# A change to a kernel

A Trainium2 kernel in raw Bass for eight cores. Each change is traced through the code before it is run; then its result is given, and at the end why.

## The inputs

From the reference program:

~~~python
D_MODEL = 1024
BATCH = 8
SEQ = 2048
DEPTH = 1
CHUNK = 64
Q_BLOCK = 128
N_MEM = 256
N_DIFF_HEADS = 4
DIFF_V_DIM = D_MODEL // 2 // N_DIFF_HEADS
DIFF_QK_DIM = DIFF_V_DIM // 2
N_FOX_HEADS = 4
FOX_HEAD_DIM = D_MODEL // 2 // N_FOX_HEADS
N_CROSS_HEADS = 4
CROSS_HEAD_DIM = D_MODEL // N_CROSS_HEADS
N_BUCKETS = 32
MAX_DISTANCE = 128
N_GROUPS = 4
EXPERTS_PER_GROUP = 4
N_EXPERTS = N_GROUPS * EXPERTS_PER_GROUP
TOP_K_IN_GROUP = 2
D_EXPERT = D_MODEL // 2
FORGET_BIAS_INIT = 2.0
EPS = 1e-6
NEG_INF = -1e30
DIFF_WIDTH = N_DIFF_HEADS * DIFF_V_DIM
FOX_WIDTH = N_FOX_HEADS * FOX_HEAD_DIM
MIX_WIDTH = DIFF_WIDTH + FOX_WIDTH
COL_SIZES = [
    N_DIFF_HEADS * 2 * DIFF_QK_DIM,
    N_DIFF_HEADS * 2 * DIFF_QK_DIM,
    DIFF_WIDTH,
    FOX_WIDTH,
    FOX_WIDTH,
    FOX_WIDTH,
    N_FOX_HEADS,
]
IN_COLS = sum(COL_SIZES)
SPLITS = [int(v) for v in np.cumsum(COL_SIZES)[:-1]]
def setup_inputs(seed: int = 0) -> dict:
    key = jax.random.key(seed)
    ks = iter(jax.random.split(key, 48))
    L, D = DEPTH, D_MODEL
    def nrm(shape, scale):
        return scale * jax.random.normal(next(ks), shape, jnp.float32)
    def gain(shape):
        return 1.0 + nrm(shape, 0.02)
    return {
        "x": nrm((BATCH, SEQ, D), 1.0),
        "mem": nrm((BATCH, N_MEM, D), 1.0),
        "rel_bias": nrm((N_BUCKETS, N_DIFF_HEADS), 0.5),
        "norm_mix_g": gain((L, D)),
        "w_in": nrm((L, D, IN_COLS), D ** -0.5),
        "b_forget": FORGET_BIAS_INIT + nrm((L, N_FOX_HEADS), 0.1),
        "diff_q_norm_g": gain((L, DIFF_QK_DIM)),
        "diff_k_norm_g": gain((L, DIFF_QK_DIM)),
        "diff_lambda_q1": nrm((L, DIFF_QK_DIM), 0.1),
        "diff_lambda_k1": nrm((L, DIFF_QK_DIM), 0.1),
        "diff_lambda_q2": nrm((L, DIFF_QK_DIM), 0.1),
        "diff_lambda_k2": nrm((L, DIFF_QK_DIM), 0.1),
        "diff_subln_g": gain((L, DIFF_V_DIM)),
        "fox_q_norm_g": gain((L, FOX_HEAD_DIM)),
        "fox_k_norm_g": gain((L, FOX_HEAD_DIM)),
        "fox_out_norm_g": gain((L, FOX_HEAD_DIM)),
        "w_out": nrm((L, MIX_WIDTH, D), MIX_WIDTH ** -0.5),
        "norm_cross_g": gain((L, D)),
        "norm_mem_g": gain((L, D)),
        "w_cq": nrm((L, D, D), D ** -0.5),
        "w_ckv": nrm((L, D, 2 * D), D ** -0.5),
        "cross_q_norm_g": gain((L, CROSS_HEAD_DIM)),
        "cross_k_norm_g": gain((L, CROSS_HEAD_DIM)),
        "w_co": nrm((L, D, D), D ** -0.5),
        "norm_ffn_g": gain((L, D)),
        "w_group_router": nrm((L, D, N_GROUPS), D ** -0.5),
        "b_group_router": nrm((L, N_GROUPS), 0.01),
        "w_expert_router": nrm((L, D, N_EXPERTS), D ** -0.5),
        "b_expert_router": nrm((L, N_EXPERTS), 0.01),
        "w_exp_gate": nrm((L, N_EXPERTS, D, D_EXPERT), D ** -0.5),
        "w_exp_up": nrm((L, N_EXPERTS, D, D_EXPERT), D ** -0.5),
        "w_exp_down": nrm((L, N_EXPERTS, D_EXPERT, D), D_EXPERT ** -0.5),
    }
~~~

## The kernel

This version passes the check below. Parts that the changes do not touch are left out, as marked.

~~~python
import math
from contextlib import ExitStack
import numpy as np
import concourse.bass as bass
import concourse.mybir as mybir
from concourse.bass_utils import run_bass_kernel_spmd
F32 = mybir.dt.float32
BF16 = mybir.dt.bfloat16
AF = mybir.ActivationFunctionType
ALU = mybir.AluOpType
AX = mybir.AxisListType
S = 2048
D = 1024
NT = 16
# ... lines 15 to 24 left out
    def at(self, *event, by=1):
        self.count += by
        self.table[event] = self.count
        return self.sem
    def no(self, *event):
        if self.counted is None:
            return 0
        return self.counted[self.name][event]
    def all(self):
        if self.counted is None:
            return 0
        return max(self.counted[self.name].values())
# ... lines 37 to 40 left out
    def wait_ge(self, signal, value):
        if value > self.passed.get(signal.name, 0):
            self.passed[signal.name] = value
            self.e.wait_ge(signal.sem, value)
def _t5_bucket_np(rel):
# ... lines 46 to 49 left out
    nf = np.maximum(n, 1).astype(np.float32)
    large = max_exact + (np.log(nf / np.float32(max_exact)) / np.float32(math.log(128 / max_exact))
                         * np.float32(nb - max_exact)).astype(np.int32)
    large = np.minimum(large, nb - 1)
    return ret + np.where(n < max_exact, n, large)
B_ID, B_BLK, B_ONE, B_STRI, B_IOTA, B_MF, B_MD = (128 * i for i in range(7))
F_TRI, F_ONE = 0, 128
P_PP, P_LAM, P_BF, P_RT, P_C15, P_GAIN, P_RB = 0, 10, 266, 270, 290, 294, 550
# ... lines 58 to 65 stand in the diff
    ones = np.ones((128, 128), dtype=np.float32)
    half = np.concatenate([(p == f), ((p // 64) == (f // 64)), ones, (p < f), f * ones, np.where(p <= f, 0.0, NEG),
                           np.where((p >= 64) & (f < 64), NEG, 0.0)], axis=1).astype(np.float32)
    full = np.concatenate([(p <= f), ones], axis=1).astype(np.float32)
    line = np.zeros((32, 384), dtype=np.float32)
    line[_t5_bucket_np((127 - np.arange(384)).astype(np.int32)), np.arange(384)] = 1.0
    return half, full, line
def _make_route_consts():
# ... lines 74 to 82 stand in the diff
    c[:, R_P + 1:R_P + 2] = p + 1
    return c
def moe_tiles():
    return [(slot * PER + pos, slot) for pos in range(PER) for slot in range(NSLOT) if slot * PER + pos < NTILE - 1]
# ... lines 87 to 94 left out
def start_walk():
# ... lines 96 to 108 left out
    def values(k):
        return [("mV", k, 0), ("mV", k, 1)]
    chunks = sum([head(f) for f in range(12)], []) + memory(0) + head(12) + head(13) + memory(1) + head(14) + values(0) + head(15) + values(1)
    after = {2: [("gate", 1)], 4: [("biasT",)], 8: [("split",)], 12: [("turnk", 0)], 14: [("turnk", 1)], 16: [("turnq", 0)], 18: [("turnq", 1)]}
    last = None
    for n, st in enumerate(chunks):
# ... lines 115 to 117 left out
        last = st if st[0] != "mV" else None
# ... lines 119 to 143 left out
def query_walk():
    walk = []
    for n in range(NT + 6):
        if n < NT:
            walk.append(("res", n, 0))
        late = n >= NT
# ... lines 150 to 174 left out
def build_program(counted=None):
    nc = bass.Bass("TRN2", target_bir_lowering=False)
    def din(name, shape):
        return nc.dram_tensor(name, list(shape), F32, kind="ExternalInput").ap()
# ... lines 179 to 191 left out
    full_d = din("full", [128, 256])
    line_d = din("line", [32, 384])
    par_d = din("par", [128, P_W])
    rcst_d = din("rcst", [128, R_W])
# ... lines 196 to 212 stand in the diff
    hss = sb("hss", [128, 16])
    fl = sb("fl", [128, 16, 4])
    cumL = sb("cumL", [128, 16, 4])
    wrt = sb("wrt", [128, 8, 20], BF16)
    wfb = sb("wfb", [128, 32], BF16)
# ... lines 218 to 224 stand in the diff
    bta = sb("bt", [128, 2048], BF16)
    eta = sb("et", [128, 4096], BF16)
    aux = sb("aux", [128, 8192], BF16)
    kTc = sb("kTc", [128, 4, 2, 256], BF16)
    vc = sb("vc", [128, 2, 4, 256], BF16)
# ... lines 230 to 235 stand in the diff
    pp = par[:, P_PP:P_PP + 10]
    lamw = par[:, P_LAM:P_LAM + 256].rearrange("p (k n) -> p k n", n=64)
    gfree = [par[:, P_GAIN + 128 * i:P_GAIN + 128 * (i + 1)] for i in range(2)]
# ... lines 239 to 258 left out
    rbB = rsa[0:32, 0:512].rearrange("p (h n) -> p h n", n=128)
# ... lines 260 to 263 left out
    xres = big[:, 0:32768].bitcast(F32).rearrange("p (t n) -> p t n", n=D)
# ... lines 265 to 269 left out
    line_ps = [ps[2][:, 0:384], ps[3][:, 0:384], ps[5][:, 0:384], ps[4][:, 128:512]]
# ... lines 271 to 282 left out
    yb = [h2flat[:, 12288:14336].bitcast(F32), h2flat[:, 14336:16384].bitcast(F32), kflat.bitcast(F32)]
    NY = len(yb)
    xrow = [aux[:, 1024 * i:1024 * (i + 1)] for i in range(4)]
    hrow = ET + [vflat[:, 0:1024], vflat[:, 1024:2048]]
# ... lines 287 to 292 stand in the diff
    M12 = kflat.bitcast(F32)[:, 0:512].rearrange("p (k t e) -> p k t e", k=2, t=16)
    prod = kflat.bitcast(F32)[:, 512:1024]
    maskb = vflat[:, 0:272]
    cmpb = vflat.bitcast(F32)[:, 256:1024]
    RT = rsb[0]
    RU = rsb[1]
    B1 = mflat[:, 12288:16384].rearrange("p (i b) -> p i b", b=128)
    V1 = h2flat[:, 12288:12288 + 3072].rearrange("p (i a) -> p i a", a=2 * NTILE)
    A1 = bta[:, 0:1536].rearrange("p (i a) -> p i a", a=NTILE)
    signals = []
    def signal(name):
        s = Signal(nc, name, counted)
        signals.append(s)
        return s
    got_half = signal("got_half")
    got_full = signal("got_full")
    got_par = signal("got_par")
    got_rcst = signal("got_rcst")
# ... lines 311 to 361 left out
    route_v = signal("route_v")
    route_a = signal("route_a")
# ... lines 364 to 377 left out
    tail_added = signal("tail_added")
# ... lines 379 to 387 left out
    row_stored = [signal(f"row_stored{i}") for i in range(4)]
    got_gu = [signal(f"got_gu{i}") for i in range(4)]
# ... lines 390 to 395 stand in the diff
    p_use = numbered(start, ("V", "A", "mA", "mV"))
    p_back = {k: st for st, k in p_use.items()}
    q_use = numbered(start, ("A", "mA"))
# ... lines 399 to 416 left out
    def norm_src(stage, t):
        return xst[norm_no[stage, t] % 4] if stage < 2 else xres[:, t, :]
    def heads(p):
        return PAIRS[p] if p < FOX else PAIRS[p][:1]
    out_third = [2, 0]
    tiles = moe_tiles()
# ... lines 423 to 431 stand in the diff
    ed, same = RU[:, 176:176 + NTILE], RU[:, 224:224 + NTILE]
    empty, where = RU[:, 272:272 + NTILE], RU[:, 320:320 + NTILE]
    tileb, rowb = RU[:, 416:432].bitcast(BF16), RU[:, 432:448].bitcast(BF16)
    def sp_program(sp):
        e = sp.e
        def load_rows(stage, t):
# ... lines 438 to 441 left out
            e.dma_start(out=xst[n % 4], in_=src[t * 128:(t + 1) * 128, :]).then_inc(got_x[n % 4].at(stage, t, by=16), 16)
# ... lines 443 to 450 left out
        e.dma_start(out=bt_d.rearrange("(p r) -> p r", r=1536), in_=btl.rearrange("p h v -> p (h v)")).then_inc(line_stored.at(by=16), 16)
# ... lines 452 to 454 left out
        for h in range(4):
            e.dma_start(out=BTf[:, h, :],
                        in_=bt_d[127:127 + 128 * 1535].rearrange("(p r) -> p r", r=1535)[:, 384 * h:384 * h + 256]).then_inc(got_bias.at(h, by=16), 16)
# ... lines 458 to 464 stand in the diff
        for p in range(6):
            sp.wait_ge(score_mm, score_mm.no(p, len(STEPS) - 1))
            if p == 5:
                load_gain(3)
            for H in heads(p):
                for t in (H, H + 8):
                    e.dma_start(out=xres[:, t, :], in_=x_d[t * 128:(t + 1) * 128, :]).then_inc(got_xres[t].at(by=16), 16)
        for t in range(NT):
            sp.wait_ge(row_scaled, row_scaled.no(3, t))
            e.dma_start(out=h_d[t * 128:(t + 1) * 128, :], in_=xrow[t % 4]).then_inc(row_stored[t % 4].at(t, by=16), 16)
# ... lines 475 to 481 stand in the diff
        def load_f(f):
            if f >= 12:
                po.wait_ge(proj_mm, proj_mm.no("A", f - 12, 3))
            e.dma_start(out=wslot[f % 12], in_=wqk_d[f]).then_inc(got_f[f % 12].at(f, by=16), 16)
        def load_third(k, src, what):
            e.dma_start(out=wring[k], in_=src).then_inc(got_third[k].at(*what, by=16), 16)
        def convert(n):
            ex, k = divmod(n, 3)
            dst = wgu_d[ex * 128:(ex + 1) * 128, k * 4096:(k + 1) * 4096] if k < 2 else wdn_d[ex * 128:(ex + 1) * 128, :]
            e.dma_start(out=dst, in_=w_exp_d[ex][:, k * 4096:(k + 1) * 4096]).then_inc(converted.at(n, by=16), 16)
        e.dma_start(out=half[:], in_=half_d[:, :]).then_inc(got_half.at(by=16), 16)
# ... lines 493 to 534 left out
        for st in walk:
            if st[0] == "AV":
                pace = st
            elif st[0] == "convert":
                po.wait_ge(value_mm, value_mm.no(pace[1], pace[2]))
                convert(st[1])
                if pace[1] == FOX and got_cq[2].count == 0:
                    for h in range(2, 4):
                        e.dma_start(out=wcq[h], in_=w_cq_d[h]).then_inc(got_cq[h].at(by=16), 16)
        for st in qwalk:
            if st[0] == "res":
                pace = st
            elif st[0] == "convert":
                po.wait_ge(res_mm, res_mm.no(0, pace[1], pace[2]))
                convert(st[1])
        po.wait_ge(res_mm, res_mm.no(0, NT - 1, 1))
        for hf in range(2):
# ... lines 552 to 558 stand in the diff
                                 bounds_check=last_weight, oob_is_err=False).then_inc(got_gu[slot].at(i, by=16), 16)
        def load_dn(i):
            a, slot = tiles[i]
            e.indirect_dma_start(out=wdn[slot], out_offset=None, in_=wdn_d, in_offset=bass.IndirectOffsetOnAxis(ap=idxw[:, a:a + 1], axis=0),
                                 bounds_check=last_weight, oob_is_err=False).then_inc(got_dn[slot].at(i, by=16), 16)
        def gather(i):
            a, _ = tiles[i]
            if i >= NH:
                po.wait_ge(rows_turned, rows_turned.no(i - NH))
            e.indirect_dma_start(out=hrow[i % NH], out_offset=None, in_=h_d, in_offset=bass.IndirectOffsetOnAxis(ap=idxt[:, a:a + 1], axis=0),
                                 bounds_check=last_token, oob_is_err=False).then_inc(got_rows[i % NH].at(i, by=16), 16)
        po.wait_ge(row_turned, row_turned.all())
        po.wait_ge(row_ss, row_ss.all())
        for k in range(4):
            e.memset(hrow[k], 0.0).then_inc(rows_zeroed.at(k), 1)
        po.wait_ge(converted, converted.all())
        po.wait_ge(res_mm, res_mm.all())
        for k in range(4):
            po.wait_ge(row_stored[k], row_stored[k].all())
        po.wait_ge(route_mm, route_mm.all())
        po.wait_ge(route_v, route_v.no("idxw"))
# ... lines 580 to 586 stand in the diff
        load_dn(1)
        load_gu(2)
        for k in (4, 5):
            e.memset(hrow[k], 0.0).then_inc(rows_zeroed.at(k), 1)
        load_dn(2)
        po.wait_ge(rows_zeroed, rows_zeroed.all())
# ... lines 593 to 596 left out
        for i, (a, slot) in enumerate(tiles):
            if i >= 1 and i - 1 + NH < n_sent:
                gather(i - 1 + NH)
            if i + NSLOT < n_sent:
                po.wait_ge(gu_mm, gu_mm.no(i, 1))
                load_gu(i + NSLOT)
# ... lines 603 to 608 stand in the diff
        for t in range(NT):
# ... lines 610 to 618 stand in the diff
            n = norm_no[stage, t]
            b = n % 2
            pe.wait_ge(row_scaled, row_scaled.no(stage, t))
# ... lines 622 to 641 left out
        for st in start:
            if st[0] == "row":
                turn(st[1], st[2])
            elif st[0] == "bias":
# ... lines 646 to 652 stand in the diff
                pe.wait_ge(got_wf, got_wf.all())
                pe.wait_ge(col_stored, col_stored.no(0, t))
                for c in range(8):
# ... lines 656 to 738 left out
        for st in walk:
            if st[0] == "S":
# ... lines 741 to 748 left out
                dst = psS[k % 2]
                keys, cols = slice(j * 128, (j + 1) * 128), slice(i0 * 128, i0 * 128 + ncol)
                if p >= FOX:
                    near = max(0, min(nb, 2 - (i0 - j)))
                    for c in range(2):
                        rows = slice(64 * c, 64 * c + 64)
# ... lines 755 to 882 left out
        pe.wait_ge(route_v, route_v.no("mask"))
        e.matmul(ps[1][:, 0:272], lhsT=stri, rhs=maskb, start=True, stop=False)
        for t in range(NT):
# ... lines 886 to 892 stand in the diff
                pe.wait_ge(route_v, route_v.no("B", 1))
            i = e.matmul(ps[2][:, 0:2 * NTILE], lhsT=B1[:, k, :], rhs=V1[:, k, :], start=(k == 0), stop=(k == 31))
# ... lines 895 to 904 left out
        for i in range(n_sent + 1):
            if i < n_sent:
                a, slot = tiles[i]
# ... lines 908 to 927 left out
            if i >= 1:
                slot = tiles[i - 1][1]
# ... lines 930 to 942 left out
    def act_program(ac):
        e = ac.e
        def rows(stage, t):
# ... lines 946 to 955 left out
            e.activation(out=root, in_=total, func=AF.Ln, scale=1.0 / D, bias=EPS).then_inc(row_rstd.at("ln", stage, t), 1)
            ac.wait_ge(row_rstd, row_rstd.no("ln", stage, t))
            e.activation(out=root, in_=root, func=AF.Exp, scale=-0.5).then_inc(row_rstd.at(stage, t), 1)
# ... lines 959 to 967 stand in the diff
            if st[0] == "row":
                if ahead:
                    rows(*ahead.pop(0))
# ... lines 971 to 973 left out
            elif st[0] == "V":
                _, t, hf = st
                ac.wait_ge(proj_mm, proj_mm.no(*st))
                e.activation(out=vaug[:, t, 4 * hf:4 * hf + 4, 0:128], in_=ps[p_use[st] % 4].rearrange("p (h n) -> p h n", n=128),
                             func=AF.Copy).then_inc(v_out.at(t, hf), 1)
# ... lines 979 to 1047 left out
        for st in cwalk:
# ... lines 1049 to 1055 left out
            elif st[0] == "AV":
# ... lines 1057 to 1062 left out
                ac.wait_ge(cv_recip, cv_recip.no("ln", tg, h))
                e.activation(out=rsb[u % 2], in_=rsb[u % 2], func=AF.Exp, scale=-1.0).then_inc(cv_recip.at(tg, h), 1)
        for t in range(NT):
# ... lines 1066 to 1075 stand in the diff
                ac.wait_ge(gu_mm, gu_mm.no(i - 2, 1))
            e.activation(out=xTb[i % 2], in_=psb[6].rearrange("p (c n) -> p c n", n=128), func=AF.Copy).then_inc(xT_done.at(i), 1)
        ac.wait_ge(route_v, route_v.all())
# ... lines 1079 to 1095 left out
    def dve_program(dv):
# ... lines 1097 to 1115 left out
            e.tensor_copy(out=rbB, in_=par[0:32, P_RB:P_RB + 4].unsqueeze(2).broadcast_to([32, 4, 128])).then_inc(made_lam.at("rbB"), 1)
# ... lines 1117 to 1120 left out
                e.tensor_tensor(out=lamw[:, 2 * k, :], in0=lamw[:, 2 * k, :], in1=lamw[:, 2 * k + 1, :], op=ALU.mult).then_inc(made_lam.at("prod", k), 1)
# ... lines 1122 to 1133 left out
                    e.tensor_tensor(out=cumL[:], in0=cumL[:], in1=k4[:, :, :, r], op=ALU.subtract).then_inc(aug_set.at("rest", r), 1)
# ... lines 1135 to 1156 left out
                e.tensor_tensor(out=BTf[:, :, 0:128], in0=BTf[:, :, 0:128], in1=maskd.unsqueeze(1).broadcast_to([128, 4, 128]), op=ALU.add).then_inc(bias_done.at("mask"), 1)
# ... lines 1158 to 1195 left out
        for st in walk:
            if st[0] == "O":
                _, p, I = st
                g = (p, I)
                def after(what):
                    dv.wait_ge(head_v, head_v.no(g, what))
# ... lines 1202 to 1273 left out
        dv.wait_ge(got_rcst, got_rcst.all())
        dv.wait_ge(route_mm, route_mm.all())
        e.tensor_tensor(out=rl[:], in0=ps[3][:].rearrange("p (t n) -> p t n", n=32)[:, :, 0:20], in1=par[:, P_RT:P_RT + 20].unsqueeze(1).broadcast_to([128, NT, 20]),
# ... lines 1277 to 1327 stand in the diff
        rank = ps[1][:, 0:256].rearrange("p (t e) -> p t e", e=16)
        e.tensor_tensor(out=pk, in0=M12[:], in1=rank.unsqueeze(1).broadcast_to([128, 2, 16, 16]), op=ALU.mult).then_inc(route_v.at("rm"), 1)
        after("rm")
        e.tensor_reduce(out=rnk, in_=pk2, axis=AX.X, op=ALU.add).then_inc(route_v.at("r"), 1)
        c16 = cmpb[:, 0:256].rearrange("p (e m) -> p e m", m=16)
        e.tensor_tensor(out=c16, in0=ps[1][:, 256:272].unsqueeze(2).broadcast_to([128, 16, 16]),
                        in1=rcst[:, R_THR:R_THR + 16].unsqueeze(1).broadcast_to([128, 16, 16]), op=ALU.is_gt).then_inc(route_v.at("ovc"), 1)
        after("ovc")
        e.tensor_reduce(out=ov, in_=c16, axis=AX.X, op=ALU.add).then_inc(route_v.at("ov"), 1)
        after("ov")
        e.tensor_tensor(out=c16, in0=rcst[:, R_LT:R_LT + 256].rearrange("p (e f) -> p e f", f=16),
                        in1=ov.unsqueeze(1).broadcast_to([128, 16, 16]), op=ALU.mult).then_inc(route_v.at("cumc"), 1)
        after("cumc")
        e.tensor_reduce(out=cum, in_=c16, axis=AX.X, op=ALU.add).then_inc(route_v.at("cum"), 1)
        after("cum")
        e.tensor_tensor(out=cumi, in0=cum, in1=ov, op=ALU.add).then_inc(route_v.at("cumi"), 1)
        after("cumi")
        ct = cmpb[:, 0:NTILE * 15].rearrange("p (a e) -> p a e", e=15)
        e.tensor_tensor(out=ct, in0=rcst[:, R_IOTA:R_IOTA + NTILE].unsqueeze(2).broadcast_to([128, NTILE, 15]),
                        in1=cumi[:, 0:15].unsqueeze(1).broadcast_to([128, NTILE, 15]), op=ALU.is_ge).then_inc(route_v.at("edc"), 1)
        e.memset(same, 0.0).then_inc(route_v.at("same0"), 1)
# ... lines 1349 to 1358 stand in the diff
        after("r")
        cq = cmpb[:, 0:480].rearrange("p (i m) -> p i m", m=15)
        e.tensor_tensor(out=cq, in0=rnk.unsqueeze(2).broadcast_to([128, 32, 15]),
                        in1=rcst[:, R_THR + 1:R_THR + 16].unsqueeze(1).broadcast_to([128, 32, 15]), op=ALU.is_ge).then_inc(route_v.at("qc"), 1)
        after("qc")
        e.tensor_reduce(out=quo, in_=cq, axis=AX.X, op=ALU.add).then_inc(route_v.at("q"), 1)
        e.tensor_tensor(out=pk2, in0=M12[:].rearrange("p k t e -> p (k t) e"), in1=cum.unsqueeze(1).broadcast_to([128, 32, 16]),
                        op=ALU.mult).then_inc(route_v.at("tilec"), 1)
        after("tilec")
        e.scalar_tensor_tensor(out=rowb, in0=quo, scalar=-128.0, in1=rnk, op0=ALU.mult, op1=ALU.add).then_inc(route_v.at("row"), 1)
        e.tensor_reduce(out=tilef, in_=pk2, axis=AX.X, op=ALU.add).then_inc(route_v.at("tilef"), 1)
        after("tilef")
        e.tensor_tensor(out=tileb, in0=tilef, in1=quo, op=ALU.add).then_inc(route_v.at("tile"), 1)
        after("tile")
        e.tensor_tensor(out=A1, in0=tileb.unsqueeze(2).broadcast_to([128, 32, NTILE]),
                        in1=iotab[:, 0:NTILE].unsqueeze(1).broadcast_to([128, 32, NTILE]), op=ALU.is_equal).then_inc(route_v.at("A"), 1)
# ... lines 1375 to 1387 stand in the diff
        e.tensor_scalar(out=empty, in0=tp, scalar1=0.5, scalar2=8192.0, op0=ALU.is_lt, op1=ALU.mult).then_inc(route_v.at("empty"), 1)
        after("where0")
# ... lines 1390 to 1395 stand in the diff
                if i >= 3:
                    dv.wait_ge(down_mm, down_mm.no(i - 3, 1))
                e.tensor_copy(out=aTb[(i - 1) % 2], in_=psb[7][:, 0:512].rearrange("p (f n) -> p f n", n=128)).then_inc(aT_done.at(i - 1), 1)
            if i < n_sent:
# ... lines 1400 to 1403 left out
                e.tensor_tensor(out=ab[i % 2], in0=sil[i % 2], in1=ps[2 + i % 2][:], op=ALU.mult).then_inc(a_done.at(i), 1)
            if i >= 1:
                dv.wait_ge(down_mm, down_mm.no(i - 1, 1))
# ... lines 1407 to 1419 stand in the diff
    act_program(Stream(nc.scalar))
    dve_program(Stream(nc.vector))
# ... lines 1422 to 1424 left out
def _rows(w, n):
    return w.reshape(8, 128, n).transpose(1, 0, 2).reshape(128, 8 * n)
def kernel(**inputs):
# ... lines 1428 to 1432 left out
    half, full, line = _make_consts()
# ... lines 1434 to 1436 left out
    par = np.zeros((128, P_W), dtype=np.float32)
    par[:, 0] = np.tile(p["diff_q_norm_g"], 2)
    par[:, 1] = np.tile(p["diff_k_norm_g"], 2)
# ... lines 1440 to 1474 left out
~~~

## The check

Each version is built for the chip and then run in the instruction-level simulator with its race detector on. The run must end, and the outputs must be finite and agree with the reference within bounds. A version can fail by a data race, a semaphore race, a deadlock, NaN or inf, wrong values, a read of memory that it has not written, or a refusal by the build. The simulator fills memory that was never written with NaN and refuses most reads of bytes that still belong to an earlier tile.

## Change 1, to the kernel above

~~~diff
--- before.py
+++ after.py
@@ -58,8 +58,9 @@
 P_W = 554
 NSLOT, PER = 4, 12
 NTILE = NSLOT * PER
-R_IOTA, R_STRI, R_TOK, R_PRI, R_THR, R_LT, R_P = 0, 128, 256, 288, 292, 308, 564
-R_W = 566
+R_IOTA, R_TOK, R_THR, R_LT, R_P, R_TIE, R_SLOT = 0, 128, 160, 176, 432, 434, 450
+R_W = 454
+EARLY = 28
 def _make_consts():
     p = np.arange(128)[:, None]
     f = np.arange(128)[None, :]
@@ -74,9 +75,10 @@
     c = np.zeros((128, R_W), dtype=np.float32)
     p = np.arange(128)[:, None]
     c[:, R_IOTA:R_IOTA + 128] = np.arange(128)
-    c[:, R_STRI:R_STRI + 128] = p < np.arange(128)
     c[:, R_TOK:R_TOK + 32] = np.arange(32) % 16
-    c[:, R_PRI:R_PRI + 4] = 4 - np.arange(4)
+    e, f = np.arange(4)[:, None], np.arange(4)[None, :]
+    c[:, R_TIE:R_TIE + 16] = np.where(f < e, 0.0, np.where(f > e, 2e-38, 1.0)).reshape(1, 16)
+    c[:, R_SLOT:R_SLOT + 3] = PER * np.arange(1, 4)
     c[:, R_THR:R_THR + 16] = 128 * np.arange(16)
     c[:, R_LT:R_LT + 256] = (np.arange(16)[None, :] < np.arange(16)[:, None]).reshape(1, 256)
     c[:, R_P:R_P + 1] = p
@@ -196,17 +198,15 @@
     out_d = nc.dram_tensor("out", [S, D], F32, kind="ExternalOutput").ap()
     wgu_d = nc.dram_tensor("wgu", [16 * 128, 8192], BF16, kind="Internal").ap()
     wdn_d = nc.dram_tensor("wdn", [16 * 128, 4096], BF16, kind="Internal").ap()
-    y_d = nc.dram_tensor("yrows", [(NTILE - 1) * 128, D], F32, kind="Internal").ap()
+    ye_d = nc.dram_tensor("yearly", [EARLY * 128, D], F32, kind="Internal").ap()
+    yl_d = nc.dram_tensor("ylate", [(NTILE - 1 - EARLY) * 128, D], F32, kind="Internal").ap()
     bt_d = nc.dram_tensor("btline", [128 * 1536], F32, kind="Internal").ap()
     h_d = nc.dram_tensor("hrows", [S, D], BF16, kind="Internal").ap()
     es = ExitStack()
     def sb(name, shape, dt=F32):
         return es.enter_context(nc.sbuf_tensor(name, list(shape), dt))
     half = sb("half_sb", [128, 896], BF16)
-    full = sb("full_sb", [128, 256])
-    line = sb("line_sb", [32, 384])
-    par = sb("par_sb", [128, P_W])
-    rcst = sb("rcst_sb", [128, R_W])
+    misc = sb("misc", [128, 2048])
     lams = sb("lams", [128, 8])
     sm = sb("sm", [128, 8])
     rcp = sb("rcp", [128, 8])
@@ -218,7 +218,10 @@
     rl = sb("rl", [128, 16, 20])
     idxw = sb("idxw", [128, NTILE], mybir.dt.int32)
     idxt = sb("idxt", [128, NTILE], mybir.dt.int32)
-    idxy = sb("idxy", [128, 32], mybir.dt.int32)
+    idxe = sb("idxe", [128, 32], mybir.dt.int32)
+    idxl = sb("idxl", [128, 32], mybir.dt.int32)
+    gke = sb("gke", [128, 32])
+    gkl = sb("gkl", [128, 32])
     gk = sb("gk", [128, 32])
     sqa = sb("sq", [128, 1024], BF16)
     rsa = sb("rs", [128, 1024])
@@ -230,6 +233,8 @@
     wrall = sb("wrall", [128, 12288], BF16)
     mixT = sb("mixT", [128, 8, S], BF16)
     big = sb("big", [128, 49408], BF16)
+    par, full, rcst = misc[:, 0:P_W], misc[:, P_W:P_W + 256], misc[:, P_W + 256:P_W + 256 + R_W]
+    line = misc[0:32, 1280:1664]
     ident, blk, ones = half[:, B_ID:B_ID + 128], half[:, B_BLK:B_BLK + 128], half[:, B_ONE:B_ONE + 128]
     stri, iotab = half[:, B_STRI:B_STRI + 128], half[:, B_IOTA:B_IOTA + 128]
     maskf, maskd = half[:, B_MF:B_MF + 128], half[:, B_MD:B_MD + 128]
@@ -287,6 +292,7 @@
     NH = len(hrow)
     xTb = [rsb[i].bitcast(BF16).rearrange("p (c n) -> p c n", n=128) for i in range(2)]
     tail = [mflat[:, 2048 * i:2048 * (i + 1)].bitcast(F32) for i in range(8)]
+    early = [misc[:, 1024 * i:1024 * (i + 1)] for i in range(2)]
     ab = [bta[:, 512 * i:512 * (i + 1)] for i in range(2)]
     aTb = [bta[:, 1024 + 512 * i:1024 + 512 * (i + 1)].rearrange("p (f n) -> p f n", n=128) for i in range(2)]
     sil = sqb
@@ -390,6 +396,9 @@
     got_dn = [signal(f"got_dn{i}") for i in range(4)]
     got_rows = [signal(f"got_rows{i}") for i in range(6)]
     sent = [signal(f"sent{i}") for i in range(3)]
+    got_early = [signal(f"got_early{i}") for i in range(2)]
+    early_added = signal("early_added")
+    values_done = signal("values_done")
     got_tail = [signal(f"got_tail{i}") for i in range(4)]
     start = start_walk()
     walk = attention_walk()
@@ -423,9 +432,8 @@
     n_sent = len(tiles)
     def bc4(ap2):
         return ap2.unsqueeze(2).broadcast_to([128, NT, 4])
-    pri = rcst[:, R_PRI:R_PRI + 4].unsqueeze(1).broadcast_to([128, NT, 4])
-    mg, eg, sel, m1 = (RT[:, 64 * i:64 * (i + 1)].rearrange("p (t g) -> p t g", g=4) for i in range(4))
-    m2 = RT[:, 256:320].rearrange("p (t g) -> p t g", g=4)
+    mg, eg, sel, ranke = (RT[:, 64 * i:64 * (i + 1)].rearrange("p (t g) -> p t g", g=4) for i in range(4))
+    rankg = RT[:, 256:320].rearrange("p (t g) -> p t g", g=4)
     gmax, sumg, pg, v1, v2, dd, e2, tmp1 = (RT[:, 320 + 16 * i:336 + 16 * i] for i in range(8))
     rnk, quo, tilef, slot_row = (RU[:, 32 * i:32 * (i + 1)] for i in range(4))
     ov, cum, cumi = RU[:, 128:144], RU[:, 144:160], RU[:, 160:176]
@@ -458,7 +466,7 @@
         load_gain(1)
         load_rows(1, 0)
         load_rows(1, 1)
-        e.dma_start(out=rcst[:], in_=rcst_d[:, :]).then_inc(got_rcst.at(by=16), 16)
+        e.dma_start(out=rcst, in_=rcst_d[:, :]).then_inc(got_rcst.at(by=16), 16)
         sp.wait_ge(aug_turned, aug_turned.all())
         sp.wait_ge(proj_mm, proj_mm.all())
         load_gain(2)
@@ -475,7 +483,8 @@
         for i, (a, slot) in enumerate(tiles):
             sp.wait_ge(y_lower, y_lower.no(i))
             sp.wait_ge(y_upper, y_upper.no(i))
-            e.dma_start(out=y_d[a * 128:(a + 1) * 128, :], in_=yb[i % NY]).then_inc(sent[i % NY].at(i, by=16), 16)
+            dst = ye_d[i * 128:(i + 1) * 128, :] if i < EARLY else yl_d[(i - EARLY) * 128:(i - EARLY + 1) * 128, :]
+            e.dma_start(out=dst, in_=yb[i % NY]).then_inc(sent[i % NY].at(i, by=16), 16)
         sp.wait_ge(out_stored, out_stored.all())
     def pool_program(po):
         e = po.e
@@ -552,7 +561,8 @@
             load_third(out_third[hf], w_co_d[hf], ("co", hf))
         last_weight = e.to_reg(16 * 128 - 1)
         last_token = e.to_reg(S - 1)
-        last_y = e.to_reg((NTILE - 1) * 128 - 1)
+        last_early = e.to_reg(EARLY * 128 - 1)
+        last_late = e.to_reg((NTILE - 1 - EARLY) * 128 - 1)
         def load_gu(i):
             a, slot = tiles[i]
             e.indirect_dma_start(out=wgu[slot], out_offset=None, in_=wgu_d, in_offset=bass.IndirectOffsetOnAxis(ap=idxw[:, a:a + 1], axis=0),
@@ -580,7 +590,10 @@
         load_gu(0)
         load_dn(0)
         load_gu(1)
-        po.wait_ge(route_v, route_v.all())
+        po.wait_ge(route_v, route_v.no("A"))
+        e.tensor_tensor(out=V1[:, :, NTILE:2 * NTILE], in0=A1, in1=rcst[:, R_TOK:R_TOK + 32].unsqueeze(2).broadcast_to([128, 32, NTILE]),
+                        op=ALU.mult).then_inc(values_done.at(), 1)
+        po.wait_ge(route_v, route_v.no("idxt"))
         po.wait_ge(rows_zeroed, rows_zeroed.no(3))
         for i in range(4):
             gather(i)
@@ -603,6 +616,18 @@
             if i >= 1 and i - 1 + NSLOT < n_sent:
                 po.wait_ge(down_mm, down_mm.no(i - 1, 1))
                 load_dn(i - 1 + NSLOT)
+            t = i - EARLY - 2
+            if 0 <= t < NT:
+                for k in range(NY):
+                    last = max(n for n in range(EARLY) if n % NY == k)
+                    po.wait_ge(sent[k], sent[k].no(last))
+                po.wait_ge(route_v, route_v.all())
+                for k in range(2):
+                    if t >= 1:
+                        po.wait_ge(early_added, early_added.no(t - 1, k))
+                    e.indirect_dma_start(out=early[k], out_offset=None, in_=ye_d,
+                                         in_offset=bass.IndirectOffsetOnAxis(ap=idxe[:, 16 * k + t:16 * k + t + 1], axis=0),
+                                         bounds_check=last_early, oob_is_err=False).then_inc(got_early[k].at(t, by=16), 16)
         po.wait_ge(down_mm, down_mm.all())
         for k in range(NY):
             po.wait_ge(sent[k], sent[k].all())
@@ -610,9 +635,9 @@
             if t >= 4:
                 po.wait_ge(tail_added, tail_added.no(t - 4, 1))
             for k in range(2):
-                e.indirect_dma_start(out=tail[2 * (t % 4) + k], out_offset=None, in_=y_d,
-                                     in_offset=bass.IndirectOffsetOnAxis(ap=idxy[:, 16 * k + t:16 * k + t + 1], axis=0),
-                                     bounds_check=last_y, oob_is_err=False).then_inc(got_tail[t % 4].at(t, k, by=16), 16)
+                e.indirect_dma_start(out=tail[2 * (t % 4) + k], out_offset=None, in_=yl_d,
+                                     in_offset=bass.IndirectOffsetOnAxis(ap=idxl[:, 16 * k + t:16 * k + t + 1], axis=0),
+                                     bounds_check=last_late, oob_is_err=False).then_inc(got_tail[t % 4].at(t, k, by=16), 16)
     def pe_program(pe):
         e = pe.e
         def turn(stage, t):
@@ -646,7 +671,7 @@
                 pe.wait_ge(got_full, got_full.all())
                 pe.wait_ge(made_lam, made_lam.no("rbB"))
                 for h in range(4):
-                    i = e.matmul(line_ps[h], lhsT=rbB[:, h, :], rhs=line[:, :], start=True, stop=True)
+                    i = e.matmul(line_ps[h], lhsT=rbB[:, h, :], rhs=line, start=True, stop=True)
                 i.then_inc(bias_mm.at(), 1)
             elif st[0] == "logit":
                 t = st[1]
@@ -886,7 +911,8 @@
             i = e.matmul(ps[1][:, 16 * (t + 1):272].rearrange("p (t e) -> p t e", e=16), lhsT=ones,
                          rhs=maskb[:, 16 * t:16 * (t + 1)].unsqueeze(1).broadcast_to([128, NT - t, 16]), start=False, stop=(t == NT - 1))
         i.then_inc(rank_mm.at(), 1)
-        pe.wait_ge(route_v, route_v.no("values"))
+        pe.wait_ge(values_done, values_done.all())
+        pe.wait_ge(route_v, route_v.no("B", 0))
         pe.wait_ge(route_a, route_a.no("VP"))
         for k in range(32):
             if k == 16:
@@ -959,9 +985,9 @@
         flf = fl[:].rearrange("p t h -> p (t h)")
         first = [(st[1], st[2]) for st in start if st[0] == "row"]
         rows(*first[0])
-        e.dma_start(out=par[:], in_=par_d[:, :]).then_inc(got_par.at(by=16), 16)
-        e.dma_start(out=line[:], in_=line_d[:, :]).then_inc(got_full.at(0, by=16), 16)
-        e.dma_start(out=full[:], in_=full_d[:, :]).then_inc(got_full.at(1, by=16), 16)
+        e.dma_start(out=par, in_=par_d[:, :]).then_inc(got_par.at(by=16), 16)
+        e.dma_start(out=line, in_=line_d[:, :]).then_inc(got_full.at(0, by=16), 16)
+        e.dma_start(out=full, in_=full_d[:, :]).then_inc(got_full.at(1, by=16), 16)
         rows(*first[1])
         ahead = first[2:]
         for st in start:
@@ -1066,10 +1092,10 @@
             rows(3, t)
         ac.wait_ge(route_v, route_v.no("eg"))
         e.activation(out=eg, in_=eg, func=AF.Exp).then_inc(route_a.at("eg"), 1)
+        ac.wait_ge(route_v, route_v.no("A"))
+        e.activation(out=V1[:, :, 0:NTILE], in_=A1, func=AF.Copy, scale=rcst[:, R_P + 1:R_P + 2]).then_inc(route_a.at("VP"), 1)
         ac.wait_ge(route_v, route_v.no("dd"))
         e.activation(out=e2, in_=dd, func=AF.Exp).then_inc(route_a.at("e2"), 1)
-        ac.wait_ge(route_v, route_v.no("A"))
-        e.activation(out=V1[:, :, 0:NTILE], in_=A1, func=AF.Copy, scale=rcst[:, R_P + 1:R_P + 2]).then_inc(route_a.at("VP"), 1)
         def store_xT(i):
             ac.wait_ge(rows_turned, rows_turned.no(i))
             if i >= 2:
@@ -1277,51 +1303,43 @@
                         op=ALU.add).then_inc(route_v.at("logits"), 1)
         def after(what):
             dv.wait_ge(route_v, route_v.no(what))
-        def first_of_max(mask, values, top, what):
-            e.tensor_reduce(out=top, in_=values, axis=AX.X, op=ALU.max).then_inc(route_v.at(what, "max"), 1)
-            dv.wait_ge(route_v, route_v.no(what, "max"))
-            e.tensor_tensor(out=mask, in0=values, in1=bc4(top), op=ALU.is_equal).then_inc(route_v.at(what, "eq"), 1)
-            dv.wait_ge(route_v, route_v.no(what, "eq"))
-            e.tensor_tensor(out=mask, in0=mask, in1=pri, op=ALU.mult).then_inc(route_v.at(what, "pri"), 1)
-            dv.wait_ge(route_v, route_v.no(what, "pri"))
-            e.tensor_reduce(out=tmp1, in_=mask, axis=AX.X, op=ALU.max).then_inc(route_v.at(what, "best"), 1)
-            dv.wait_ge(route_v, route_v.no(what, "best"))
-            e.tensor_tensor(out=mask, in0=mask, in1=bc4(tmp1), op=ALU.is_equal).then_inc(route_v.at(what), 1)
+        def ranks(rank, values, what):
+            d = prod[:, 0:256].rearrange("p (t e f) -> p t e f", e=4, f=4)
+            e.tensor_tensor(out=d, in0=values.unsqueeze(2).broadcast_to([128, NT, 4, 4]), in1=values.unsqueeze(3).broadcast_to([128, NT, 4, 4]),
+                            op=ALU.subtract).then_inc(route_v.at(what, "less"), 1)
+            dv.wait_ge(route_v, route_v.no(what, "less"))
+            d3 = prod[:, 0:256].rearrange("p (t n) -> p t n", n=16)
+            e.tensor_tensor(out=d3, in0=d3, in1=rcst[:, R_TIE:R_TIE + 16].unsqueeze(1).broadcast_to([128, NT, 16]), op=ALU.is_ge).then_inc(route_v.at(what, "ge"), 1)
+            dv.wait_ge(route_v, route_v.no(what, "ge"))
+            e.tensor_reduce(out=rank, in_=d, axis=AX.X, op=ALU.add).then_inc(route_v.at(what), 1)
         after("logits")
-        first_of_max(mg, rl[:, :, 0:4], gmax, "mg")
-        e.tensor_tensor(out=eg, in0=rl[:, :, 0:4], in1=bc4(gmax), op=ALU.subtract).then_inc(route_v.at("eg"), 1)
+        ranks(rankg, rl[:, :, 0:4], "rankg")
+        after("rankg")
+        p4 = prod[:, 0:256].rearrange("p (t e g) -> p t e g", e=4, g=4)
+        e.tensor_scalar(out=mg, in0=rankg, scalar1=0.0, scalar2=None, op0=ALU.is_equal).then_inc(route_v.at("mg"), 1)
         after("mg")
-        p4 = prod[:, 0:256].rearrange("p (t e g) -> p t e g", e=4, g=4)
-        e.tensor_tensor(out=p4, in0=rl[:, :, 4:20].rearrange("p t (g e) -> p t e g", e=4),
-                        in1=mg.unsqueeze(2).broadcast_to([128, NT, 4, 4]), op=ALU.mult).then_inc(route_v.at("pick"), 1)
+        e.tensor_tensor(out=p4, in0=mg.unsqueeze(2).broadcast_to([128, NT, 4, 4]),
+                        in1=rl[:, :, 4:20].rearrange("p t (g e) -> p t e g", e=4), op=ALU.mult).then_inc(route_v.at("pick"), 1)
         after("pick")
         e.tensor_reduce(out=sel, in_=p4, axis=AX.X, op=ALU.add).then_inc(route_v.at("sel"), 1)
+        e.memset(maskb[:, 256:272], 0.0).then_inc(route_v.at("mask0"), 1)
         after("sel")
-        first_of_max(m1, sel, v1, "m1")
-        after("m1")
-        e.scalar_tensor_tensor(out=sel, in0=m1, scalar=-1e30, in1=sel, op0=ALU.mult, op1=ALU.add).then_inc(route_v.at("rest"), 1)
-        after("rest")
-        first_of_max(m2, sel, v2, "m2")
-        e.tensor_tensor(out=dd, in0=v2, in1=v1, op=ALU.subtract).then_inc(route_v.at("dd"), 1)
-        after("m2")
-        for k, mk in ((0, m1), (1, m2)):
-            e.tensor_tensor(out=M12[:, k].rearrange("p t (g e) -> p t g e", e=4), in0=mg.unsqueeze(3).broadcast_to([128, NT, 4, 4]),
-                            in1=mk.unsqueeze(2).broadcast_to([128, NT, 4, 4]), op=ALU.mult).then_inc(route_v.at("M", k), 1)
-        e.memset(maskb[:, 256:272], 0.0).then_inc(route_v.at("mask0"), 1)
-        dv.wait_ge(route_v, route_v.no("M", 1))
-        e.tensor_tensor(out=maskb[:, 0:256].rearrange("p (t e) -> p t e", e=16), in0=M12[:, 0], in1=M12[:, 1], op=ALU.add).then_inc(route_v.at("mask"), 1)
-        dv.wait_ge(route_a, route_a.no("eg"))
-        e.tensor_reduce(out=sumg, in_=eg, axis=AX.X, op=ALU.add).then_inc(route_v.at("sumg"), 1)
-        after("sumg")
-        e.reciprocal(out=pg, in_=sumg).then_inc(route_v.at("pg"), 1)
-        dv.wait_ge(route_a, route_a.no("e2"))
-        e.tensor_scalar(out=dd, in0=e2, scalar1=1.0, scalar2=None, op0=ALU.add).then_inc(route_v.at("den"), 1)
-        after("den")
-        e.reciprocal(out=dd, in_=dd).then_inc(route_v.at("iden"), 1)
-        after("iden")
-        e.tensor_tensor(out=gk[:, 0:16], in0=dd, in1=pg, op=ALU.mult).then_inc(route_v.at("g1"), 1)
-        after("g1")
-        e.tensor_tensor(out=gk[:, 16:32], in0=gk[:, 0:16], in1=e2, op=ALU.mult).then_inc(route_v.at("g2"), 1)
+        ranks(ranke, sel, "ranke")
+        after("ranke")
+        def chosen(out, scalar, op, what):
+            c = prod[:, 256:320].rearrange("p (t e) -> p t e", e=4)
+            e.tensor_scalar(out=c, in0=ranke, scalar1=scalar, scalar2=None, op0=op).then_inc(route_v.at(what, "rank"), 1)
+            dv.wait_ge(route_v, route_v.no(what, "rank"))
+            e.tensor_tensor(out=out.rearrange("p t (g e) -> p t g e", e=4), in0=c.unsqueeze(2).broadcast_to([128, NT, 4, 4]),
+                            in1=mg.unsqueeze(3).broadcast_to([128, NT, 4, 4]), op=ALU.mult).then_inc(route_v.at(what), 1)
+        chosen(maskb[:, 0:256].rearrange("p (t e) -> p t e", e=16), 2.0, ALU.is_lt, "mask")
+        after("mask")
+        chosen(M12[:, 0], 0.0, ALU.is_equal, "M1")
+        after("M1")
+        chosen(M12[:, 1], 1.0, ALU.is_equal, "M2")
+        e.tensor_reduce(out=gmax, in_=rl[:, :, 0:4], axis=AX.X, op=ALU.max).then_inc(route_v.at("gmax"), 1)
+        after("gmax")
+        e.tensor_tensor(out=eg, in0=rl[:, :, 0:4], in1=bc4(gmax), op=ALU.subtract).then_inc(route_v.at("eg"), 1)
         pk = prod.rearrange("p (k t e) -> p k t e", k=2, t=16)
         pk2 = prod.rearrange("p (i e) -> p i e", e=16)
         dv.wait_ge(rank_mm, rank_mm.all())
@@ -1349,10 +1367,10 @@
         after("edc")
         e.tensor_reduce(out=ed, in_=ct, axis=AX.X, op=ALU.add).then_inc(route_v.at("ed"), 1)
         after("ed")
-        for slot in range(NSLOT):
-            e.tensor_tensor(out=same[:, slot * PER + 1:(slot + 1) * PER], in0=ed[:, slot * PER + 1:(slot + 1) * PER],
-                            in1=ed[:, slot * PER:(slot + 1) * PER - 1], op=ALU.is_equal).then_inc(route_v.at("same", slot), 1)
-        dv.wait_ge(route_v, route_v.no("same", NSLOT - 1))
+        by_slot = [x.rearrange("p (s n) -> p s n", n=PER) for x in (same, ed)]
+        e.tensor_tensor(out=by_slot[0][:, :, 1:PER], in0=by_slot[1][:, :, 1:PER], in1=by_slot[1][:, :, 0:PER - 1],
+                        op=ALU.is_equal).then_inc(route_v.at("same"), 1)
+        after("same")
         e.scalar_tensor_tensor(out=ed, in0=same, scalar=32.0, in1=ed, op0=ALU.mult, op1=ALU.add).then_inc(route_v.at("edskip"), 1)
         after("edskip")
         e.tensor_scalar(out=idxw[:], in0=ed, scalar1=128.0, scalar2=rcst[:, R_P:R_P + 1], op0=ALU.mult, op1=ALU.add).then_inc(route_v.at("idxw"), 1)
@@ -1375,13 +1393,14 @@
         e.tensor_tensor(out=B1[:, 0:16, :], in0=rowb[:, 0:16].unsqueeze(2).broadcast_to([128, 16, 128]),
                         in1=iotab.unsqueeze(1).broadcast_to([128, 16, 128]), op=ALU.is_equal).then_inc(route_v.at("B", 0), 1)
         after("A")
-        e.tensor_tensor(out=V1[:, :, NTILE:2 * NTILE], in0=A1, in1=rcst[:, R_TOK:R_TOK + 32].unsqueeze(2).broadcast_to([128, 32, NTILE]),
-                        op=ALU.mult).then_inc(route_v.at("values"), 1)
         e.tensor_tensor(out=B1[:, 16:32, :], in0=rowb[:, 16:32].unsqueeze(2).broadcast_to([128, 16, 128]),
                         in1=iotab.unsqueeze(1).broadcast_to([128, 16, 128]), op=ALU.is_equal).then_inc(route_v.at("B", 1), 1)
-        e.tensor_scalar(out=tilef, in0=tileb, scalar1=128.0, scalar2=None, op0=ALU.mult).then_inc(route_v.at("start"), 1)
-        after("start")
-        e.tensor_tensor(out=idxy[:], in0=tilef, in1=rowb, op=ALU.add).then_inc(route_v.at("idxy"), 1)
+        e.tensor_reduce(out=v1, in_=sel, axis=AX.X, op=ALU.max).then_inc(route_v.at("v1"), 1)
+        e.scalar_tensor_tensor(out=rankg, in0=ranke, scalar=1.0, in1=sel, op0=ALU.is_equal, op1=ALU.mult).then_inc(route_v.at("v2c"), 1)
+        after("v2c")
+        e.tensor_reduce(out=v2, in_=rankg, axis=AX.X, op=ALU.add).then_inc(route_v.at("v2"), 1)
+        after("v2")
+        e.tensor_tensor(out=dd, in0=v2, in1=v1, op=ALU.subtract).then_inc(route_v.at("dd"), 1)
         dv.wait_ge(table_mm, table_mm.all())
         tp, tk = ps[2][:, 0:NTILE], ps[2][:, NTILE:2 * NTILE]
         e.tensor_scalar(out=where, in0=tk, scalar1=128.0, scalar2=-1.0, op0=ALU.mult, op1=ALU.add).then_inc(route_v.at("where0"), 1)
@@ -1390,6 +1409,41 @@
         e.tensor_tensor(out=where, in0=where, in1=tp, op=ALU.add).then_inc(route_v.at("where"), 1)
         after("where")
         e.tensor_tensor(out=idxt[:], in0=where, in1=empty, op=ALU.add).then_inc(route_v.at("idxt"), 1)
+        dv.wait_ge(route_a, route_a.no("eg"))
+        e.tensor_reduce(out=sumg, in_=eg, axis=AX.X, op=ALU.add).then_inc(route_v.at("sumg"), 1)
+        at3 = prod[:, 0:96].rearrange("p (i m) -> p i m", m=3)
+        e.tensor_tensor(out=at3, in0=tileb.unsqueeze(2).broadcast_to([128, 32, 3]), in1=rcst[:, R_SLOT:R_SLOT + 3].unsqueeze(1).broadcast_to([128, 32, 3]),
+                        op=ALU.is_ge).then_inc(route_v.at("slotc"), 1)
+        after("slotc")
+        e.tensor_reduce(out=slot_row, in_=at3, axis=AX.X, op=ALU.add).then_inc(route_v.at("slot"), 1)
+        e.tensor_scalar(out=tilef, in0=tileb, scalar1=float(NSLOT), scalar2=None, op0=ALU.mult).then_inc(route_v.at("tile4"), 1)
+        after("tile4")
+        e.scalar_tensor_tensor(out=tilef, in0=slot_row, scalar=1.0 - NSLOT * PER, in1=tilef, op0=ALU.mult, op1=ALU.add).then_inc(route_v.at("order"), 1)
+        after("order")
+        e.scalar_tensor_tensor(out=tilef, in0=tilef, scalar=128.0, in1=rowb, op0=ALU.mult, op1=ALU.add).then_inc(route_v.at("idxy"), 1)
+        after("idxy")
+        e.tensor_scalar(out=quo, in0=tilef, scalar1=128.0 * EARLY, scalar2=None, op0=ALU.is_lt).then_inc(route_v.at("early"), 1)
+        e.tensor_scalar(out=rnk, in0=tilef, scalar1=128.0 * EARLY, scalar2=8192.0, op0=ALU.is_ge, op1=ALU.mult).then_inc(route_v.at("late"), 1)
+        after("late")
+        e.tensor_tensor(out=idxe[:], in0=rnk, in1=tilef, op=ALU.add).then_inc(route_v.at("idxe"), 1)
+        e.tensor_scalar(out=tilef, in0=tilef, scalar1=-128.0 * EARLY, scalar2=None, op0=ALU.add).then_inc(route_v.at("shift"), 1)
+        after("shift")
+        e.scalar_tensor_tensor(out=idxl[:], in0=quo, scalar=8192.0, in1=tilef, op0=ALU.mult, op1=ALU.add).then_inc(route_v.at("idxl"), 1)
+        e.reciprocal(out=pg, in_=sumg).then_inc(route_v.at("pg"), 1)
+        dv.wait_ge(route_a, route_a.no("e2"))
+        e.tensor_scalar(out=dd, in0=e2, scalar1=1.0, scalar2=None, op0=ALU.add).then_inc(route_v.at("den"), 1)
+        after("den")
+        e.reciprocal(out=dd, in_=dd).then_inc(route_v.at("iden"), 1)
+        after("iden")
+        e.tensor_tensor(out=gk[:, 0:16], in0=dd, in1=pg, op=ALU.mult).then_inc(route_v.at("g1"), 1)
+        after("g1")
+        e.tensor_tensor(out=gk[:, 16:32], in0=gk[:, 0:16], in1=e2, op=ALU.mult).then_inc(route_v.at("g2"), 1)
+        after("g2")
+        e.tensor_tensor(out=gke[:], in0=gk[:], in1=quo, op=ALU.mult).then_inc(route_v.at("gke"), 1)
+        after("gke")
+        e.tensor_tensor(out=gkl[:], in0=gk[:], in1=gke[:], op=ALU.subtract).then_inc(route_v.at("gkl"), 1)
+        def add_rows(t, k, rows, gate):
+            return e.scalar_tensor_tensor(out=xres[:, t, :], in0=rows, scalar=gate[:, 16 * k + t:16 * k + t + 1], in1=xres[:, t, :], op0=ALU.mult, op1=ALU.add)
         for i in range(n_sent + 1):
             if i >= 1:
                 dv.wait_ge(a_turned, a_turned.no(i - 1))
@@ -1407,13 +1461,19 @@
                 if i - 1 >= NY:
                     dv.wait_ge(sent[(i - 1) % NY], sent[(i - 1) % NY].no(i - 1 - NY))
                 e.tensor_copy(out=yb[(i - 1) % NY][:, 512:1024], in_=ps[5][:]).then_inc(y_upper.at(i - 1), 1)
+            t = i - EARLY - 3
+            if 0 <= t < NT:
+                for k in range(2):
+                    dv.wait_ge(got_early[k], got_early[k].no(t))
+                    if k == 1:
+                        dv.wait_ge(early_added, early_added.no(t, 0))
+                    add_rows(t, k, early[k], gke).then_inc(early_added.at(t, k), 1)
         for t in range(NT):
             dv.wait_ge(got_tail[t % 4], got_tail[t % 4].no(t, 1))
             for k in range(2):
                 if k == 1:
                     dv.wait_ge(tail_added, tail_added.no(t, 0))
-                e.scalar_tensor_tensor(out=xres[:, t, :], in0=tail[2 * (t % 4) + k], scalar=gk[:, 16 * k + t:16 * k + t + 1], in1=xres[:, t, :],
-                                       op0=ALU.mult, op1=ALU.add).then_inc(tail_added.at(t, k), 1)
+                add_rows(t, k, tail[2 * (t % 4) + k], gkl).then_inc(tail_added.at(t, k), 1)
     sp_program(Stream(nc.sync))
     pool_program(Stream(nc.gpsimd))
     pe_program(Stream(nc.tensor))
~~~

### Trace

1. Hunks in order.
 - Constants: R_* re-laid, `R_W = 454`, `EARLY = 28`; new tables R_TIE and R_SLOT.
 - DRAM: `y_d` becomes `ye_d` (28 tiles) and `yl_d` (19 tiles).
 - SBUF: `full`, `line`, `par`, `rcst` become views of one `misc` [128, 2048] fp32; new `idxe`, `idxl`, `gke`, `gkl`; `early[0..1]` are also views of `misc`.
 - Signals: `got_early`, `early_added`, `values_done`.
 - SP: result stores are split by tile order.
 - Pool: takes over the V1 upper half; gathers early rows inside the expert loop; the tail gathers from `yl_d`.
 - PE: waits on `values_done` and ("B", 0).
 - ACT: VP moves before e2.
 - DVE: ranks replace first_of_max; gates move after idxt; adds happen in two passes.

2. Layout of `misc`. par is columns 0..553, full 554..809, rcst 810..1263 (810 + 454 = 1264), line 1280..1663 on partitions 0..31 only. `early[0]` is columns 0..1023 and `early[1]` 1024..2047. No overlap among the four constants.

3. Does an early gather destroy a constant still in use? Pool waits `route_v.all()` before the first one. The last DVE route event is "gkl", after the reads of R_SLOT, R_THR and R_P. The ACT read of `rcst[:, R_P + 1...]` precedes `route_a` "VP", which PE awaits before the table matmuls, which DVE awaits before idxt. The Pool read of R_TOK precedes `values_done`, awaited by PE on the same path. The visible reads of par (P_RB, P_LAM, P_RT) lie before that chain. Closed by the `route_v.all()` line.

4. Ranks by hand. `d[t,e,f] = v[f] - v[e]`. R_TIE is 0.0 for f < e, 2e-38 for f > e, 1.0 on the diagonal. So f < e counts when v[f] >= v[e], f > e only when greater, and the diagonal gives 0 >= 1, false. With values 3, 5, 5, 1 the ranks are 2, 0, 1, 3: right, with the first of equals winning. `mg` is rank 0, mask is rank < 2, M1 rank 0, M2 rank 1. Each consumer has a wait, among them "less", "ge", `after("rankg")`, `after("mg")`, `after("pick")`, `after("sel")`, `after("ranke")` and "rank". `c` in prod[256:320] is rewritten only after "mask" and "M1". M12's later read comes after `after("gmax")`, which counts past M2.

5. Gates and overlays. `sumg` waits for `route_a` "eg"; `dd` is awaited by ACT for e2; `pg` precedes "iden" in the counter, so g1 is covered. prod shares kflat with yb[2], whose upper half DVE itself writes after `after("tile4")`, past the last read of prod, and RU shares rsb[1] with xTb[1], which ACT writes after `ac.wait_ge(route_v, route_v.all())`. Pool now proceeds from "idxt" to zero hrow[4] and hrow[5] in vflat; maskb and cmpb there are last read before idxt, and slotc uses prod. Nothing open.

6. Does the V1 move deadlock? Pool waits "A", multiplies, and increments; PE needs that, ("B", 0) and VP; DVE reaches ("B", 1) and "dd" without Pool, then waits `table_mm`. ACT's VP needs only "A". No cycle. The operands are SBUF, legal on GpSimd.

7. Tile order. DVE computes `4*tile - 47*slot`, i.e. `4*(12 slot + pos) - 47 slot = 4 pos + slot`, the index i in `moe_tiles()`. The full list has 48 places, one dropped, so i runs 0..46. Tiles with pos >= 7 have i >= 28 and are late. SP writes ye rows for i < 28 and yl rows for the rest; indices agree.

8. Loop trips. Pool `t = i - 30`: t = 0 at i = 30, t = 15 at i = 45. DVE `t = i - 31`: t = 0 at 31, t = 15 at 46. At i = 30 Pool waits for sends 27, 25 and 26; DVE made y_upper(27) at its i = 28. At i = 31 Pool waits early_added(0), from DVE's trip 31, whose weights (load_gu(31) at Pool trip 27, load_dn(30) at 27) and rows (gather(31) at 26) are already issued. Each got_early semaphore has one gather in flight. No deadlock or semaphore race.

9. What does a gather leave in rows it skips? For a late assignment `rnk = 8192`, so idxe is at least 8192 + 3584, beyond `last_early = 3583`, with `oob_is_err=False`. The row is not transferred, the behaviour that the kernel's own `e.memset(hrow[k], 0.0)` before gathers prepares for. Then DVE computes `early[k] * gke + xres`, with gke = 0 there. That is harmless only if the leftover bytes are finite.

10. Leftovers per buffer. `early[0]`: par, full and rcst were loaded on all 128 partitions, so finite. `tail`: mflat by then holds bf16 expert weights, whose fp32 reading looks finite; gkl = gk - gk = 0 for early rows. `early[1]`: columns 1024..1263 are rcst, written. Columns 1264..1279 are in no view but early. Columns 1280..1663 are loaded through `line` on partitions 0..31 only. Columns 1664..2047 again belong to no view but early. The diff adds no memset of `misc` or `early`, and unchanged lines cannot name either.

11. Is the first trip sure to hit it? At t = 0, k = 1 every late second choice leaves its row of early[1] as it was. About 4096 / 128 = 32 full tiles plus partial ones make roughly 40 tiles; those with `a % 12 >= 7` are late, about two fifths. Among the 128 tokens of t = 0 dozens have a late second choice. Their columns 1664..2047 are still the simulator's NaN fill, and NaN times 0 is NaN, added into xres[:, 0, :]. Later passes keep it, and it reaches the output.

12. Forecast. Steps 3 to 8 close ordering, tie breaking and indices. Step 11 holds on every schedule: NaN enters xres through unwritten columns of early[1] despite the zero gate. The cause is a read of never-written memory, and its appearance here is NaN in the output.

Verdict before the run: it produces NaN or inf (chance of passing: 4 in 100).

### Result

The version produced NaN or inf.

~~~text
NonfiniteError: misc has 34592 nan elements, 26.3916015625%
~~~

## Trying a fix

Steps 9 to 11 found it. The 34592 NaN elements are 26.39 percent of 131072, the size of `early[1]`, not of all `misc`: 12 skipped rows with 400 unwritten columns and 38 with 784 match exactly. The repair tried here is to initialise `early[1]` once, after the constants are dead and before its first gather.

~~~diff
--- before.py
+++ after.py
@@ -399,4 +399,5 @@
     got_early = [signal(f"got_early{i}") for i in range(2)]
     early_added = signal("early_added")
+    early_zeroed = signal("early_zeroed")
     values_done = signal("values_done")
     got_tail = [signal(f"got_tail{i}") for i in range(4)]
@@ -623,4 +624,7 @@
                     po.wait_ge(sent[k], sent[k].no(last))
                 po.wait_ge(route_v, route_v.all())
+                if t == 0:
+                    e.memset(early[1], 0.0).then_inc(early_zeroed.at(), 1)
+                    po.wait_ge(early_zeroed, early_zeroed.all())
                 for k in range(2):
                     if t >= 1:
~~~

Every byte of `early[1]` is finite before the first gather, so a skipped row adds zero. `route_v.all()` orders the memset after the readers of the constants, and the wait on `early_zeroed` orders the gather after it. The patch costs one semaphore, whose total over left-out lines is unknown. Leftovers in `tail` could hide a second fault, but `mflat` likely holds only finite values. A pass is likely. Chance of passing: 88 in 100.

The patched version passed the check.

The run confirms that finite leftovers in `early[1]` cure the fault, in the simulator; the patched version was not run on a chip. Both first gathers of early rows now wait for the memset. "orders the memset after the readers of the constants" and "`mflat` likely holds only finite values" rest partly on left-out lines; the pass fits them. "after the constants are dead" is stricter than needed: zeroing at the start only the bytes that no constant's load writes would also serve, though that was not run.

## Why change 1 failed

The deciding rule is the check's NaN fill plus the code's read of `early[1]` on all 128 partitions, skipped rows included: a zero gate does not cancel NaN. Before the change, `y_d` was gathered only into `tail`, and no index into it was pushed out of bounds; `idxw` and `idxt` already were, for other gathers. On a chip the bytes would be whatever SBUF held; harm depends on whether they read as NaN or inf.

The trace in hindsight. The forecast was right, by the true cause; steps 9 to 11 decided it. Step 12 is false where it says "its appearance here is NaN in the output": the message names `misc`, the operand. The end of step 11, "it reaches the output", is likewise not what the run reported. Its estimate, dozens of late second choices, agrees with the 50 rows that fit the count. The failing result leaves the ordering claims of steps 3 to 8 to the patched version, whose simulator pass found no fault in them; nothing about the chip follows. Step 3 spoke only of visible reads of par and named no read of `full` or `line`, though PE's `rhs=line` is printed, so the step left the order of those reads and of any left-out read of par unproved. Step 10's "looks finite" for `tail` was a guess that the pass bears out in the simulator only.

To carry over. When a gather skips out-of-bounds rows and its buffer is then read with the skipped rows included, check that every byte of that read has been written and reads as finite, on each partition read, since a zero gate does not remove a leftover NaN or inf.
